# A change to a kernel

A Trainium2 kernel in raw Bass. Each change is traced through the code before it is run; then its result is given, and at the end why.

## The inputs

From the reference program:

~~~python
D_MODEL = 2048
BATCH = 1
SEQ = 512
DEPTH = 1
DEC_BATCH = 8
DEC_SEQ = 1
PAST_LEN = 4096
PAGE_SIZE = 128
D_HG = D_MODEL // 2
D_NSA = D_MODEL - D_HG
HG_DK = 128
HG_DV = 128
HG_HEADS = D_HG // HG_DK
HG_CHUNK = 32
NSA_DH = 64
NSA_HEADS = D_NSA // NSA_DH
NSA_KV_HEADS = 4
NSA_GROUP = NSA_HEADS // NSA_KV_HEADS
KV_DIM = NSA_KV_HEADS * NSA_DH
CMP_L = 32
CMP_D = 16
CMP_R = CMP_L // CMP_D
CMP_HID = 2 * NSA_DH
SLC_L = 64
N_SEL = 16
WINDOW = 512
SLC_QBLK = 16
WIN_QBLK = 128
D_IN = 4 * D_HG + 2 * D_NSA + 6 * KV_DIM + 3 * NSA_HEADS
ALPHA = (2.0 * DEPTH) ** 0.25
BETA = (8.0 * DEPTH) ** -0.25
LN_EPS = 1e-5
RMS_EPS = 1e-6
FORCED_SCORE = 1e4
kernel_name = 'hymba_hgrn2_nsa_decode_step'
_drawn_inputs = setup_inputs
def setup_inputs(seed: int = 0) -> dict:
    key = jax.random.key(seed)
    ks = jax.random.split(key, 16)
    nrm = jax.random.normal
    f32 = jnp.float32
    n_pages = PAST_LEN // PAGE_SIZE
    n_pool = (DEC_BATCH * n_pages * 5) // 4
    win_buf = min(WINDOW, PAST_LEN)
    x_prompt = nrm(ks[0], (BATCH, SEQ, D_MODEL), f32)
    x_sample = nrm(ks[1], (DEC_BATCH, DEC_SEQ, D_MODEL), f32)
    cache_kv = nrm(ks[2], (DEPTH, n_pool, PAGE_SIZE, 4, NSA_KV_HEADS, NSA_DH), f32)
    cache_win = nrm(ks[3], (DEPTH, DEC_BATCH, win_buf, 2, NSA_KV_HEADS, NSA_DH), f32)
    state_hgrn = 0.5 * nrm(ks[4], (DEPTH, DEC_BATCH, HG_HEADS, HG_DK, HG_DV), f32)
    page_table = jax.random.permutation(ks[5], n_pool)[:DEC_BATCH * n_pages].reshape(DEC_BATCH, n_pages).astype(jnp.int32)
    w_in = nrm(ks[6], (DEPTH, D_MODEL, D_IN), f32) * D_MODEL ** -0.5
    hg_lb = nrm(ks[7], (DEPTH + 1, D_HG), f32)
    hg_norm_g = 1.0 + 0.02 * nrm(ks[8], (DEPTH, D_HG), f32)
    cmp_w1 = nrm(ks[9], (DEPTH, 2, CMP_L, NSA_DH, CMP_HID), f32) * (CMP_L * NSA_DH) ** -0.5
    cmp_w2 = nrm(ks[10], (DEPTH, 2, CMP_HID, NSA_DH), f32) * CMP_HID ** -0.5
    cmp_pe = 0.5 * nrm(ks[11], (DEPTH, 2, CMP_L, NSA_DH), f32)
    w_out = nrm(ks[12], (DEPTH, D_MODEL, D_MODEL), f32) * (BETA * D_MODEL ** -0.5)
    ln_g = 1.0 + 0.02 * nrm(ks[13], (DEPTH, D_MODEL), f32)
    ln_b = 0.02 * nrm(ks[14], (DEPTH, D_MODEL), f32)
    return {'x_prompt': x_prompt, 'x_sample': x_sample, 'cache_kv': cache_kv, 'cache_win': cache_win,
            'state_hgrn': state_hgrn, 'page_table': page_table, 'w_in': w_in, 'hg_lb': hg_lb,
            'hg_norm_g': hg_norm_g, 'cmp_w1': cmp_w1, 'cmp_w2': cmp_w2, 'cmp_pe': cmp_pe,
            'w_out': w_out, 'ln_g': ln_g, 'ln_b': ln_b}
def setup_inputs(seed=0):
    import zlib
    import numpy as np
    out = dict(_drawn_inputs(seed))
    spreads = {}
    factors = {'cache_kv': 7.487, 'hg_norm_g': 8.0, 'ln_g': 2.755, 'ln_b': 2.788}
    for name, (base, spread) in spreads.items():
        noise = np.random.default_rng([zlib.crc32(name.encode()), seed]).standard_normal(out[name].shape)
        drawn = base * np.exp(spread * noise) if base else spread * noise
        out[name] = jnp.asarray(drawn.astype(out[name].dtype))
    for name, factor in factors.items():
        out[name] = (out[name] * factor).astype(out[name].dtype)
    return out
~~~

## The kernel

This version passes the check below. Parts that the changes do not touch are left out, as marked.

~~~python
from contextlib import ExitStack
import numpy as np
import concourse.bass as bass
from concourse import mybir
F32 = mybir.dt.float32
I32 = mybir.dt.int32
U32 = mybir.dt.uint32
ALU = mybir.AluOpType
ACT = mybir.ActivationFunctionType
AX_X = mybir.AxisListType.X
P = 128
D = 2048
# ... lines 13 to 19 left out
KVH, G, DH = 4, 4, 64
CL, CD = 32, 16
SL = 64
NSEL = 16
# ... lines 24 to 98 left out
    def sem(name):
        made.append(nc.alloc_semaphore(prefix + name))
        return made[-1]
    ctx.callback(release)
    return sem
class Leads:
    def __init__(self, *sems):
        self.sems = sems
    def give(self, eng):
        for s in self.sems:
            eng.sem_inc(s, 1)
    def after(self, eng, s, n):
        eng.wait_ge(s, n + any(s is x for x in self.sems))
def hgrn_phase(nc, io, keep):
# ... lines 113 to 115 left out
    with ExitStack() as ctx:
        sb = lambda name, shape, dt=F32: ctx.enter_context(nc.sbuf_tensor(name, shape, dt))
        ps = lambda name, shape: ctx.enter_context(nc.psum_tensor(name, shape, F32))
        sem = _semaphores(nc, ctx)
# ... lines 120 to 125 left out
        hp = sb("hp", [P, 4])
# ... lines 127 to 139 left out
        pj = [ps(f"pj{n}", [P, 2, 512]) for n in range(2)]
        lev = ps("lev", [P, NLEV, P])
        pO = ps("pO", [P, 512])
        pM = ps("pM", [P, NQT, P])
# ... lines 144 to 161 left out
        after = leads.after
# ... lines 163 to 219 left out
        def _(pe):
            def project(h, j, first, end):
                b = j % 2
                entry = isinstance(h, int) and h == 0 and j == 0
                if first == 0:
# ... lines 225 to 228 left out
                for k in range(first, end):
# ... lines 230 to 238 left out
            def turn_values(h):
# ... lines 240 to 245 left out
                nc.tensor.transpose(pO[0:NB, 0:P], hi[:, SEQ:T], ident).then_inc(s_t, 1)
# ... lines 247 to 269 left out
            def outputs(h):
                after(pe, s_e, h + 1)
                for c in range(NQT):
                    cols = slice(c * P, (c + 1) * P)
                    after(pe, at, 4 * h + c + 1)
                    nc.tensor.matmul(pO[:, cols], Vn[:, c, :], AT[:, c, :], start=True, stop=(c == 0))
                    if c:
                        after(pe, st, 4 * h + c)
                        after(pe, qa_r, h + 1)
                        nc.tensor.matmul(pO[:, cols], St[:, c - 1, :], qA[:, cols], start=False, stop=True)
# ... lines 280 to 332 left out
        def _(act):
            def empty(h, j, free=None):
# ... lines 335 to 337 left out
                nc.scalar.activation(raw[j][:].rearrange("p (a t) -> p a t", a=2), pj[j % 2][:, :, 0:TH],
                                     ACT.Copy).then_inc(evac, 1)
            def keep_strip(j):
                after(act, proj, 4 * HG + j + 1)
                nc.scalar.activation(keep["old"][:, j].rearrange("p (a t) -> p a t", a=2), pj[j % 2][:, :, 0:TH],
                                     ACT.Copy).then_inc(evac, 1)
            def first(h):
# ... lines 345 to 359 left out
            def values(h):
                after(act, v_t, h + 1)
                nc.scalar.activation(Vn[:], pM[:], ACT.Copy).then_inc(v_e, 1)
# ... lines 363 to 369 left out
            def decayed(h):
                after(act, kd_t, h + 1)
                nc.scalar.activation(kdn[:], pM[:], ACT.Copy).then_inc(kd_e, 1)
# ... lines 373 to 384 left out
            with act.Fori(0, HG - 1) as i:
                first(i)
# ... lines 387 to 396 left out
            first(h)
# ... lines 398 to 407 left out
        def _(v):
# ... lines 409 to 457 left out
            def decode_states(h):
                after(v, s_t, h + 1)
                nc.vector.tensor_copy(vrow[:], pO[0:NB, 0:P]).then_inc(s_e, 1)
# ... lines 461 to 485 left out
            def finish(h):
# ... lines 487 to 489 left out
                nc.vector.tensor_copy(osb[:, 0:SEQ], pO[:]).then_inc(o_c, 1)
# ... lines 491 to 510 left out
class Chain:
    def __init__(self, eng, sem, i, n, plain=None):
        self.eng, self.sem, self.start, self.n, self.k, self.plain = eng, sem, i * n, n, 0, plain
    def __call__(self, instruction, before_plain=False):
        instruction.then_inc(self.sem, 1)
        self.k += 1
        self.eng.wait_ge(self.sem, self.start + self.k)
        if before_plain:
            self.plain(self.eng)
    def end(self):
        assert self.k == self.n, self.k
def need(eng, sem, n):
    if n > 0:
        eng.wait_ge(sem, n)
def middle_phase(nc, io, keep):
# ... lines 526 to 551 left out
    with ExitStack() as ctx:
        sb = lambda name, shape, dt=F32: ctx.enter_context(nc.sbuf_tensor(name, shape, dt))
        ps = lambda name, shape: ctx.enter_context(nc.psum_tensor(name, shape, F32))
        sem = _semaphores(nc, ctx, "m_")
# ... lines 556 to 578 left out
        pj = ps("mpj", [P, 2, 512])
        pS = [ps(f"mpS{n}", [P, 2, 512]) for n in range(2)]
        pT, pO = ps("mpT", [P, 512]), ps("mpO", [P, 512])
# ... lines 582 to 606 left out
        def bank(s):
            return pS[0] if s < HEAD and s % 2 else pj
# ... lines 609 to 622 left out
        def _(sp):
# ... lines 624 to 626 left out
            def load(s):
                need(sp, proj, s - 1)
# ... lines 629 to 646 left out
        def _(pe):
            def project(s, a, b):
                if a == 0:
                    need(pe, w_in[s % 2], 16 * (s // 2 - 2))
                    need(pe, evac, before(s) + 1)
# ... lines 652 to 659 left out
            def page_rows():
                pe.wait_ge(pag_w, 1)
                nc.tensor.transpose(pS[1][:, 1, 400:400 + 2 * NB], pagw.rearrange("p g s -> p (g s)"),
                                    ident[0:2 * NB, 0:2 * NB]).then_inc(pag_t, 1)
            def turn(s):
                pe.wait_ge(evac, s + 1)
                need(pe, copied, s - 1)
                src, out = home(s), (pT, pO)[s % 2]
                for c in range(NQT):
                    mm = nc.tensor.transpose(out[:, c * P:(c + 1) * P], src[:, c * P:(c + 1) * P], ident)
                if s < NKV:
                    need(pe, new_c, s // 4)
                    mm = nc.tensor.transpose(pS[1][0:NB, 0, (s % 4) * P:(s % 4 + 1) * P], src[:, SEQ:T], ident)
                mm.then_inc(turned, 1)
            def hidden(kind):
# ... lines 675 to 678 left out
                out = pS[1][:, 1, 0:320].rearrange("p (a h n) -> p a h n", a=2, h=KVH + 1)
# ... lines 680 to 684 left out
            def compressed():
                pe.wait_ge(hs_r, 2)
                out = pS[1][:, 1]
# ... lines 688 to 695 left out
            def scores(U):
                i, hp, g, brs, qt = unit(U)
                if brs is None:
# ... lines 699 to 703 left out
                need(pe, p_e, U - 1)
                if brs is None:
                    for qr in range(NQT):
                        mm = nc.tensor.matmul(pS[U % 2][:, 0, 64 * qr:64 * qr + 64], q[i % 2][:, qr * P:(qr + 1) * P],
                                              kbd[:, hp].rearrange("p a n -> p (a n)"), start=True, stop=True)
                else:
                    n = (qt + 1) * P
                    for par in range(2):
                        rows = slice(par * DH, (par + 1) * DH)
                        mm = nc.tensor.matmul(pS[U % 2][:, par, 0:len(brs) * n], q[i % 2][rows, qt * P:(qt + 1) * P],
# ... lines 714 to 716 left out
            def turn_weights(U, par):
# ... lines 718 to 725 left out
                if par == 0:
                    need(pe, pe_v, U)
                else:
                    pe.wait_ge(pe_a, U + 1)
                if brs is None:
# ... lines 731 to 735 left out
            def values(U):
# ... lines 737 to 740 left out
                if br is None:
                    need(pe, fin, i)
                    for qr in range(NQT):
                        for par in range(2):
                            h = 2 * hp + par
                            mm = nc.tensor.matmul(pO[par * DH:(par + 1) * DH, qr * P:(qr + 1) * P],
                                                  vcm[:, qr, h * DH:(h + 1) * DH], PTc[:, par, :],
                                                  start=(qr == 0), stop=False)
                else:
                    for c in range(NQT):
                        for par in range(2):
                            a = ((2 * br + 3) * 2 + hp) * P + par * DH
                            mm = nc.tensor.matmul(pO[par * DH:(par + 1) * DH, c * P:SEQ], NV[:, c, a:a + DH],
# ... lines 754 to 786 left out
        def _(act):
            def empty(s):
# ... lines 789 to 794 left out
                nc.scalar.activation(home(s).rearrange("p (a t) -> p a t", a=2), bank(s)[:, :, 0:TH],
                                     ACT.Copy).then_inc(evac, 1)
# ... lines 797 to 802 left out
            def hidden():
                act.wait_ge(hid, 2)
                out = pS[1][:, 1, 0:320].rearrange("p (a h n) -> p a h n", a=2, h=KVH + 1)
# ... lines 806 to 808 left out
            def exps(U):
                i, hp, g, brs, qt = unit(U)
                act.wait_ge(nm_r, U + 1)
                if brs is None:
                    nc.scalar.activation(cs[:], cs[:], ACT.Exp, scale=SCALE).then_inc(p_e, 1)
                    return
                need(act, pt, 2 * (U - 2))
                out, src = spans(Pb[U % 3], brs, qt), spans(pS[U % 2], brs, qt)
                for par in range(2):
                    for r in range(len(brs)):
                        k = par * len(brs) + r
                        ins = nc.scalar.activation(out[:, par, r], src[:, par, r], ACT.Exp,
# ... lines 821 to 823 left out
            def empty_weights(U):
                i, hp, g, brs, qt = unit(U)
                act.wait_ge(pt, 2 * U + 1)
                need(act, pv, 3 * (i - 1) + (0 if brs is None else brs[-1] + 1) + 1)
                if brs is None:
                    nc.scalar.activation(PTc[:, 0, :], pT[:, 0:P], ACT.Copy).then_inc(pe_a, 1)
                else:
                    nc.scalar.activation(blocks(brs, 0, qt), pT[:, 0:len(brs) * (qt + 1) * P].rearrange(
                        "p (r c n) -> p r c n", r=len(brs), n=P), ACT.Copy).then_inc(pe_a, 1)
            def bend(i):
                act.wait_ge(evac, ng_strip(i) + 1)
                need(act, ng_r, i)
# ... lines 836 to 855 left out
        def _(pool):
# ... lines 857 to 871 left out
            def scale(U):
                i, hp, g, brs, qt = unit(U)
                pool.wait_ge(rd_r, U + 1)
                for par in range(2):
                    if brs is None:
# ... lines 877 to 899 left out
        def _(v):
# ... lines 901 to 903 left out
            def copy_rows(s):
                v.wait_ge(turned, s + 1)
                src = (pT, pO)[s % 2]
                V.tensor_copy(NV[:, :, s * P:(s + 1) * P], src[:].rearrange("p (c n) -> p c n", c=NQT)).then_inc(copied, 1)
                if s % 4 == 3:
                    V.tensor_copy(kvn[:, (s - 3) * P:(s + 1) * P], pS[1][0:NB, 0, :]).then_inc(new_c, 1)
            def hidden():
                out = pS[1][:, 1, 0:320].rearrange("p (a h n) -> p a h n", a=2, h=KVH + 1)
# ... lines 912 to 918 left out
            def compressed():
                v.wait_ge(kct, 1)
                out = pS[1][:, 1]
# ... lines 922 to 928 left out
            def top(U):
# ... lines 930 to 932 left out
                if brs is None:
                    need(v, pt, 2 * (U - NU + 1))
                    s3 = cs[:].rearrange("p a q n -> p (a q) n")[:, :, 0:PCMP]
                    V.tensor_tensor(cs[:, :, :, 0:PCMP],
                                    pS[b][:, 0, 0:256].rearrange("p (q a n) -> p a q n", q=NQT, a=2)[:, :, :, 0:PCMP],
# ... lines 938 to 945 left out
                R = len(brs)
                row = spans(pS[b], brs, qt)
# ... lines 948 to 954 left out
            def weigh(U):
# ... lines 956 to 958 left out
                if brs is None:
# ... lines 960 to 972 left out
                R = len(brs)
# ... lines 974 to 986 left out
            def empty_weights(U):
                i, hp, g, brs, qt = unit(U)
                v.wait_ge(pt, 2 * U + 2)
                need(v, pv, 3 * (i - 1) + (0 if brs is None else brs[-1] + 1) + 1)
                if brs is None:
# ... lines 992 to 998 left out
            def finish(i):
# ... lines 1000 to 1002 left out
                V.scalar_tensor_tensor(oT[:, HG + i, 0:SEQ], pO[:], 0.5, ng[i % 2][:, 0:SEQ], ALU.mult,
# ... lines 1004 to 1009 left out
            for s in range(NKV):
                copy_rows(s)
                if s == 2:
                    v.wait_ge(pag_t, 1)
                    V.tensor_scalar(pagf, pS[1][:, 1, 400:400 + 2 * NB], 2.0 * PAGE, const[:, C_SUB:C_SUB + 1],
# ... lines 1015 to 1043 left out
def decode_output_phase(nc, io, keep):
    const, oT, gS, qS, ngS = (keep[n] for n in ("const", "oT", "gS", "qS", "ngS"))
    w1, w2v, hb = (keep[n] for n in ("w1", "w2v", "hb"))
    R, RS = KVH * G, 32 + 2 * G
    NSLC = (NSEL - 1) * SL + 1
# ... lines 1049 to 1056 left out
    with ExitStack() as ctx:
        sb = lambda name, shape, dt=F32: ctx.enter_context(nc.sbuf_tensor(name, shape, dt))
        ps = lambda name, shape: ctx.enter_context(nc.psum_tensor(name, shape, F32))
        sem = _semaphores(nc, ctx, "d_")
# ... lines 1061 to 1071 left out
        pg, pn = sb("pg", [RS, NT * P]), sb("pn", [RS, 260])
        pw = pg[:, 0:WIN]
        PTc, PTg, PTw = sb("PTcd", [P, 2, R]), sb("PTg", [P, NT, R]), sb("PTw", [P, WIN // P, R])
        col = sb("col", [RS, 16])
        gP = sb("gP", [RS, 2, NB])
        acc, om = [sb(f"acc{n}", [R, KVH * DH]) for n in range(2)], sb("om", [P, KVH * DH])
        pc = om[0:RS]
        i4, i16 = sb("i4", [RS, NBLK]), sb("i16", [RS, NBLK])
        sc, sc2 = sb("sc", [KVH, NBLK]), i4[0:KVH]
        top8, idx8 = sb("top8", [KVH, NSEL]), sb("idx8", [KVH, NSEL], U32)
        idxf, base = sb("idxf", [KVH, NSEL]), sb("base", [KVH, NSEL])
        rb = sb("rb", [KVH, NB, NBLK])
        rhs = sb("rhs", [KVH, 2, KVH, NT])
# ... lines 1085 to 1094 stand in the diff
        z.append(KV[:].rearrange("p t h d -> p (t h d)")[:, 0:D])
        gb = w1[:].rearrange("p k n e -> p k (n e)")
        yq = Vg[0:NB].rearrange("p t h d -> p (t h d)").rearrange("p (q n) -> p q n", q=NQ4)
        ys = KgT[0:NB, 0, 0:512]
        flat = hs2[:].rearrange("p a h n -> p (a h n)")
        stats = flat[:, 0:5 * NC * 6].rearrange("p (t c s) -> p t c s", t=5, c=NC)
        mv = flat[:, 128:148].rearrange("p (t s) -> p t s", t=5)
        pages_in, rb_r = sem("pages_in"), sem("rb_r")
        gp, gp_r, ps_r, pw_r = sem("gp"), sem("gp_r"), sem("ps_r"), sem("pw_r")
        x_in = [[sem("x_in0a"), sem("x_in0b")], keep["x_in1"]]
# ... lines 1105 to 1111 stand in the diff
        q_r, cs, nm_c, e_c, pn_r, ptc_e, pv_c, acc_r = (
            sem(n) for n in ("q_r", "cs", "nm_c", "e_c", "pn_r", "ptc_e", "pv_c", "acc_r"))
        imp_r, imp, sc_r, rhs_r, ix, gi_r = (sem(n) for n in ("imp_r", "imp", "sc_r", "rhs_r", "ix", "gi_r"))
        ss, nm_s, e_s, sw, nm_w, e_w = (sem(n) for n in ("ss", "nm_s", "e_s", "sw", "nm_w", "e_w"))
        pts_e, ptw_e, pv_s, pv_w, om_r, c_done = (sem(n) for n in ("pts_e", "ptw_e", "pv_s", "pv_w", "om_r", "c_done"))
# ... lines 1117 to 1121 left out
        PIECES = {
            (0, 3): "second", (1, 3): "second", (2, 3): "second", (3, 3): "second",
            (0, 1): "queries", (0, 5): "scores", (0, 8): "weights", (0, 10): "turned", (0, 11): "sums",
            (0, 12): "first", (0, 13): "values", (0, 14): "slots", (0, 15): "acc", (1, 0): "bases", (1, 5): "rows",
# ... lines 1126 to 1144 left out
                g, p = (g - 1, p) if g else (3, p - 1)
                return (name, (g, p)) if 0 <= p < NB else None
            if name:
                b = p - (2 if name.isupper() else 1)
                return (name, b) if 0 <= b < NB and not (b == NB - 1 and name in LAST.values()) else None
# ... lines 1150 to 1174 stand in the diff
                    do["product"](p, g, n)
                    then = following(p, g)
                    if n < 8 and then:
                        do["turn"](*then, n)
                    it = piece(p, g, n)
                    if it and it[0] in do:
                        do[it[0]](it[1])
                do["end"](p, g)
        @block.sync
        def _(sp):
            sp.dma_start(pages, io["pages"].to_broadcast([KVH, NB * NPAGE])).then_inc(pages_in, 16)
            def window(b):
                need(sp, pv_w, b)
                need(sp, w_out, 16 * b)
# ... lines 1189 to 1194 left out
                sp.dma_start(Vg[SL:SL + 1, NT - 1].rearrange("p h d -> p (h d)"), new(768, 256)).then_inc(new_in, 16)
                sp.wait_ge(w_in, 64 * b + 64)
                sp.dma_start(io["win_sample"][b].rearrange("(p t) e -> p t e", p=P), Wt[:]).then_inc(w_out, 16)
            loads = (0, 0), (1, 1), (0, 2), (1, 3), (0, 0), (0, 1)
            def weights(i):
# ... lines 1200 to 1208 stand in the diff
            weights(0)
            window(NB - 2)
            read(NB - 1, 3)
            weights(1)
            for n in range(2):
# ... lines 1214 to 1236 left out
        def _(pool):
            pairs = cache.rearrange("g r (s d) -> (g r s) d", d=2 * KVH * DH)
            heads = cache.rearrange("g r (s d) -> (g r s) d", d=DH)
            for n in range(2):
                nc.gpsimd.memset(XT[n][:, :, :, HSUB:HSUB + 1], 0.0).then_inc(seam, 1)
            for n in range(2):
                nc.gpsimd.memset(qbd[n][:], 0.0).then_inc(init, 1)
            nc.gpsimd.memset(pn[:], 0.0).then_inc(init, 1)
# ... lines 1245 to 1253 stand in the diff
                        in_offset=bass.IndirectOffsetOnAxis(ap=row[:, 2 * b + half, r:r + 1], axis=0),
                    ).then_inc(x_in[half][part], 16)
            def chosen(b, q):
                if q == 0:
                    pool.wait_ge(gi_r, b + 1)
                if 4 * b + q:
                    pool.wait_ge(v_r, 4 * b + q)
                    pool.wait_ge(k_c, 4 * b + q)
                for t in (2 * q, 2 * q + 1):
                    n = P if t < NT - 1 else SL
                    for h in range(KVH):
                        a = h * NT + t
                        pool.indirect_dma_start(
                            out=KV[0:n, t - 2 * q, h, :], out_offset=None, in_=heads,
                            in_offset=bass.IndirectOffsetOnAxis(ap=gi[b % 2][0:n, a:a + 1], axis=0),
                        ).then_inc(g_in, 16)
            rows(0, 0, 0)
            rows(0, 0, 1)
            for p in range(NB + 1):
                for q in range(4):
                    if p + 1 < NB:
                        rows(p + 1, 1 - q // 2, q % 2)
                    if p:
                        chosen(p - 1, q)
        @block.tensor
        def _(pe):
            def free(key):
                bank, k = place[key]
                need(pe, ev[bank], emptied[key][0])
                return bank
            def turn(g, b, u):
                k, half = g % 2, half_of(g)
                a, hp, jg = u % 2, u // 2 % 2, u // 4
                if u % 4 == 0:
                    pe.wait_ge(x_in[half][jg], 128 * b + 128)
                bank = free((g, b, u))
                for j in range(4):
                    mm = nc.tensor.transpose(tb[bank][:, j * P:(j + 1) * P],
                                             X[half][:, 2 * (4 * jg + j) + a, (2 * k + hp) * P:(2 * k + hp + 1) * P],
                                             ident)
                mm.then_inc(tr[bank], 1)
            def product(p, g, n):
                if p >= NB:
                    output(4 * (p - NB) + g, n)
                    return
# ... lines 1299 to 1308 stand in the diff
                    need(pe, hs_r[g % 2], 2 * p + g // 2)
                r, jp = divmod(n, CD // 2)
                if (p, g, n) == (0, 0, CD // 2):
                    pe.wait_ge(seam, 2)
                mm = nc.tensor.matmul(pH[g % 2][:], w1[:, g % 2, n, :], XT[g % 2][:, jp, :, r:r + HSUB],
# ... lines 1314 to 1328 left out
            def output_rows(i):
                n, load = ((0, 2), (0, 3), (1, 2), (0, 4))[i]
                pe.wait_ge(wo_in[n], 16 * load)
                need(pe, yq_r, i)
                for k in range(KT):
                    q = k % NQ4
                    mm = nc.tensor.matmul(pS[32 * q:32 * q + NB, 0:512], oT[:, k, SEQ:T], wo[n][:, k, :],
                                          start=(k < NQ4), stop=(k >= KT - NQ4))
                mm.then_inc(yp_r, 1)
            def second(which):
                g, b = which
                pe.wait_ge(hs_r[g % 2], 2 * b + g // 2 + 1)
                need(pe, k2_e, 4 * b + g)
                need(pe, gi_r, b if g else b - 1)
                if g % 2 == 0:
                    for par in range(2):
                        mm = nc.tensor.matmul(pK[par * DH:(par + 1) * DH, 0:2 * HSUB], w2v[:, 0, :],
                                              hs[g % 2].rearrange("p (a b) n -> p a b n", b=2)[:, :, par, :],
                                              start=True, stop=True)
                else:
                    for h in range(KVH):
                        mm = nc.tensor.matmul(pK[:, h * DH:(h + 1) * DH], hs[g % 2][:, h, :], w2v[:, 1, :],
# ... lines 1351 to 1357 left out
            def scores(b):
                pe.wait_ge(k2_e, 4 * b + 4)
                pe.wait_ge(q_r, b + 1)
                scores_of(b, pK[:, 256:512], kcT, NCMP).then_inc(cs, 1)
            def turned(b):
                pe.wait_ge(pn_r, b + 1)
                bank = free(("turned", b))
                for nt in range(2):
                    n = min(P, NCMP - nt * P)
                    mm = nc.tensor.transpose(tb[bank][0:n, nt * 64:nt * 64 + RS], pn[:, 1 + nt * P:1 + nt * P + n],
                                             ident[0:RS, 0:RS])
                mm.then_inc(tr[bank], 1)
            def sums(b):
                pe.wait_ge(imp_r, b + 1)
                nc.tensor.matmul(pK[0:KVH, 0:NBLK], const[0:RS, C_GRP:C_GRP + KVH], i16[:],
                                 start=True, stop=True).then_inc(imp, 1)
            def values(b):
                pe.wait_ge(ptc_e, b + 1)
                pe.wait_ge(sc_r, b + 1)
                for nt in range(2):
                    n = min(P, NCMP - nt * P)
                    mm = nc.tensor.matmul(pK[0:R, 0:256], PTc[0:n, nt, :], vc[0:n, nt, :],
                                          start=(nt == 0), stop=(nt == 1))
                mm.then_inc(pv_c, 1)
            def rows(b):
# ... lines 1383 to 1385 left out
                for a in range(2):
                    mm = nc.tensor.matmul(pK[:, 256:256 + KVH * NT], const[0:KVH, C_HALF + a * P:C_HALF + (a + 1) * P],
                                          rhs[:, a].rearrange("p h t -> p (h t)"), start=(a == 0), stop=(a == 1))
                mm.then_inc(ix, 1)
            def keys(q):
                def do(b):
                    pe.wait_ge(k_c, 4 * b + q + 1)
                    bank = free((QUARTERS[q], b))
                    for hp in range(2):
                        for t in range(2):
                            n = SL if 2 * q + t == NT - 1 else P
                            j = 2 * hp + t
                            mm = nc.tensor.transpose(tb[bank][:, j * P:j * P + n],
                                                     Kc[0:n, t, 2 * hp:2 * hp + 2, :].rearrange("p h d -> p (h d)"),
                                                     ident[0:n, 0:n])
                    mm.then_inc(tr[bank], 1)
                return do
            def turned_in(key):
                bank, k = place[key]
                pe.wait_ge(ev[bank], emptied[key][1])
# ... lines 1406 to 1411 stand in the diff
            def newest(b, hp):
                if hp == 0:
                    pe.wait_ge(w_in, 64 * b + 64)
                bank = free((f"NEWEST{hp}", b))
                for j in range(4):
                    mm = nc.tensor.transpose(tb[bank][:, j * P:(j + 1) * P], Wt[:, j, hp * P:(hp + 1) * P], ident)
                mm.then_inc(tr[bank], 1)
            def newest_scores(b):
                for hp in range(2):
                    turned_in((f"NEWEST{hp}", b))
                pe.wait_ge(e_s, b + 1)
                scores_of(b, pS, KwT, WIN).then_inc(sw, 1)
            def chosen_turned(b):
                pe.wait_ge(ps_r, b + 1)
                bank = free(("TURNED", b))
                for t in range(NT):
                    n = min(P, NSLC - t * P)
                    mm = nc.tensor.transpose(tb[bank][0:n, t * 64:t * 64 + RS], pg[:, t * P:t * P + n],
                                             ident[0:RS, 0:RS])
                mm.then_inc(tr[bank], 1)
            def chosen_values(b):
# ... lines 1433 to 1435 left out
                need(pe, om_r, b)
                for t in range(NT):
                    n = min(P, NSLC - t * P)
                    q = t % 4
                    mm = nc.tensor.matmul(pO[32 * q:32 * q + R, 0:256], PTg[0:n, t, :],
                                          Vg[0:n, t].rearrange("p h d -> p (h d)"), start=(t < 4), stop=False)
                mm.then_inc(pv_s, 1)
            def newest_turned(b):
                pe.wait_ge(pw_r, b + 1)
                bank = free(("WTURNED", b))
                for t in range(WIN // P):
                    mm = nc.tensor.transpose(tb[bank][:, t * 64:t * 64 + RS], pw[:, t * P:(t + 1) * P],
                                             ident[0:RS, 0:RS])
                mm.then_inc(tr[bank], 1)
            def newest_values(b):
                pe.wait_ge(ptw_e, b + 1)
                for t in range(WIN // P):
                    mm = nc.tensor.matmul(pO[32 * t:32 * t + R, 0:256], PTw[:, t, :], Wt[:, t, 256:512],
                                          start=False, stop=True)
                mm.then_inc(pv_w, 1)
            def done(b):
                pe.wait_ge(om_r, b + 1)
                bank = free(("DONE", b))
                for hp in range(2):
                    mm = nc.tensor.matmul(tb[bank][:, hp * R:(hp + 1) * R], om[:, hp * P:(hp + 1) * P],
                                          const[:, C_FOLD:C_FOLD + R], start=True, stop=True)
                mm.then_inc(tr[bank], 1)
            for u in range(8):
                turn(0, 0, u)
            nc.tensor.matmul(pH[1][0:RS, 0:3 * NB], const[0:R, C_SEL:C_SEL + RS], gS[:].rearrange("p n b -> p (n b)"),
                             start=True, stop=True).then_inc(gp, 1)
            program(pe, {
                "product": product, "turn": turn, "end": lambda p, g: None, "second": second, "scores": scores,
                "turned": turned, "sums": sums, "values": values, "rows": rows,
                **{QUARTERS[q]: keys(q) for q in range(4)}, "SCORES": chosen_scores, "NEWEST0": lambda b: newest(b, 0),
                "NEWEST1": lambda b: newest(b, 1), "WSCORES": newest_scores, "TURNED": chosen_turned,
# ... lines 1472 to 1483 left out
        def empty(eng, g, b, u):
            par = 0 if eng is nc.vector else 1
            a, hp, jg = u % 2, u // 2 % 2, u // 4
            bank, k = place[(g, b, u)]
            copy = (lambda d, s: nc.vector.tensor_copy(d, s)) if par == 0 else (
                lambda d, s: nc.scalar.activation(d, s, ACT.Copy))
            if u == 0:
                need(eng, hid[g % 2], 2 * b + g // 2)
                if g >= 2:
                    own = XT[g % 2][:].rearrange("p j (a b) n -> p j a b n", b=2)[:, :, :, par, :]
                    copy(own[:, :, :, HSUB:HSUB + 1], own[:, :, :, 0:1]).then_inc(edge[par], 1)
                    eng.wait_ge(edge[par], 2 * b + g - 1)
            eng.wait_ge(tr[bank], k + 1)
            src = tb[bank][:].rearrange("p (j n) -> p j n", j=4)
            copy(XT[g % 2][a * DH:(a + 1) * DH, 4 * jg:4 * jg + 4, 2 * hp + par, 0:HSUB],
# ... lines 1499 to 1514 stand in the diff
                return lambda b: empty_keys(eng, (QUARTERS[q], b), KgT[:, :, a:a + m], m,
# ... lines 1516 to 1522 stand in the diff
            def end(p, g):
                if p >= NB:
                    return
                if (p, g) == (0, 0):
                    act.wait_ge(seam, 2)
                act.wait_ge(hid[g % 2], 2 * p + g // 2 + 1)
                need(act, k2_e, 4 * p + g - 1)
                A(hs[g % 2].rearrange("p a n -> p (a n)"), pH[g % 2][:], ACT.Sigmoid,
                  bias=hb[:, g % 2:g % 2 + 1]).then_inc(sgm[g % 2], 1)
            def scores(b):
                act.wait_ge(nm_c, b + 1)
                A(pc[:, 0:NCMP], pK[0:RS, 256:256 + NCMP], ACT.Exp, bias=col[:, 1:2], scale=SCALE,
                  accum_out=col[:, 2:3]).then_inc(e_c, 1)
            def chosen_scores(b):
                act.wait_ge(nm_s, b + 1)
                A(pg[:, 0:NSLC], pS[0:RS, 0:NSLC], ACT.Exp, bias=col[:, 4:5], scale=SCALE,
                  accum_out=col[:, 5:6]).then_inc(e_s, 1)
            def newest_scores(b):
                act.wait_ge(nm_w, b + 1)
                A(pw[:], pS[0:RS, 0:WIN], ACT.Exp, bias=col[:, 8:9], scale=SCALE,
                  accum_out=col[:, 9:10]).then_inc(e_w, 1)
            def fetch(q):
                def do(b):
                    act.wait_ge(g_in, 512 * b + 128 * (q + 1))
                    if 4 * b + q:
                        bank, k = place[QUARTERS[q - 1], b if q else b - 1]
                        act.wait_ge(tr[bank], k + 1)
                    A(Kc[:], KV[:, :, :, 0:DH], ACT.Copy).then_inc(k_c, 1)
                return do
            def gather(i):
                act.wait_ge(yp_r, i + 1)
                need(act, ys_r, i)
                for q in range(NQ4):
                    ins = A(yq[:, q, :], pS[32 * q:32 * q + NB, 0:512], ACT.Copy)
# ... lines 1557 to 1578 left out
        def _(v):
# ... lines 1580 to 1589 left out
            def second(which):
                g, b = which
                v.wait_ge(k2, 4 * b + g + 1)
                half = half_of(g)
                if g % 2 == 0:
                    V.tensor_copy(kcT[:, :, half * HSUB:(half + 1) * HSUB],
                                  pK[:, 0:2 * HSUB].rearrange("p (a n) -> p a n", a=2)).then_inc(k2_e, 1)
                else:
                    V.tensor_copy(vc[:, half, :], pK[:, 0:KVH * DH]).then_inc(k2_e, 1)
            def packed(t):
                return t.rearrange("p t (h r) -> p t h r", h=2)
            def picked(bank, n, t, m):
                return tb[bank][0:n, t * 64:(t + m) * 64].rearrange("p (t h r) -> p t h r", h=2, r=32)[:, :, :, 0:2 * G]
# ... lines 1603 to 1610 left out
            def scores(b):
                c = chains["b", b] = Chain(v, bchain, b, 12)
                v.wait_ge(cs, b + 1)
                c(V.tensor_reduce(col[:, 0:1], pK[0:RS, 256:256 + NCMP], AX_X, ALU.max))
# ... lines 1615 to 1625 left out
            def turned(b):
                bank, k = place["turned", b]
                v.wait_ge(tr[bank], k + 1)
# ... lines 1629 to 1631 left out
                v.sem_inc(ev[bank], 1)
            def sums(b):
                c = chains["b", b]
                v.wait_ge(imp, b + 1)
                V.tensor_copy(sc[:, 1:NBLK - 1], pK[0:KVH, 1:NBLK - 1]).then_inc(sc_r, 1)
                v.wait_ge(sc_r, b + 1)
                c(V.max(top8[:, 0:8], sc[:]))
            def first(b):
# ... lines 1640 to 1647 left out
            def weigh(b):
                v.wait_ge(pv_c, b + 1)
                V.tensor_scalar(acc[b % 2][:], pK[0:R, 0:256], gS[:, 0, b:b + 1], None, ALU.mult).then_inc(acc_r, 1)
# ... lines 1651 to 1655 left out
            def bases(b):
# ... lines 1657 to 1659 left out
                for a in range(2):
                    half = base[:].rearrange("p (t a) -> p a t", a=2)[:, a:a + 1, :]
                    ins = V.tensor_tensor(rhs[:, a], half.to_broadcast([KVH, KVH, NT]),
# ... lines 1663 to 1665 left out
            def rows(b):
# ... lines 1667 to 1669 left out
                V.tensor_tensor(gi[b % 2][:], pK[:, 256:256 + KVH * NT], const[:, C_ROW:C_ROW + KVH * NT],
                                ALU.add).then_inc(gi_r, 1)
            def fetch(q):
                def do(b):
                    v.wait_ge(g_in, 512 * b + 128 * (q + 1))
                    need(v, pv_s, b)
                    if q < 3:
                        V.tensor_copy(Vg[:, 2 * q:2 * q + 2], KV[:, :, :, RUN - DH:RUN]).then_inc(v_r, 1)
                    else:
                        V.tensor_copy(Vg[:, NT - 2], KV[:, 0, :, RUN - DH:RUN])
                        V.tensor_copy(Vg[0:SL, NT - 1], KV[0:SL, 1, :, RUN - DH:RUN]).then_inc(v_r, 1)
                        need(v, sw, b)
                        V.tensor_copy(KgT[:, :, NSLC - 1:NSLC], keep["ksS"][:, :, b:b + 1]).then_inc(kn_r, 1)
                return do
            def chosen_scores(b):
                c = chains["c", b] = Chain(v, cchain, b, 7)
                v.wait_ge(ss, b + 1)
                c(V.tensor_reduce(col[:, 3:4], pS[0:RS, 0:NSLC], AX_X, ALU.max))
                V.tensor_scalar(col[:, 4:5], col[:, 3:4], -SCALE, None, ALU.mult).then_inc(nm_s, 1)
            def newest_scores(b):
                c = chains["c", b]
                v.wait_ge(sw, b + 1)
                c(V.tensor_reduce(col[:, 7:8], pS[0:RS, 0:WIN], AX_X, ALU.max))
                V.tensor_scalar(col[:, 8:9], col[:, 7:8], -SCALE, None, ALU.mult).then_inc(nm_w, 1)
            def chosen_turned(b):
                bank, k = place["TURNED", b]
                v.wait_ge(tr[bank], k + 1)
# ... lines 1697 to 1699 left out
                v.sem_inc(ev[bank], 1)
            def newest_turned(b):
                bank, k = place["WTURNED", b]
                v.wait_ge(tr[bank], k + 1)
                V.tensor_copy(packed(PTw[:]), picked(bank, P, 0, WIN // P)).then_inc(ptw_e, 1)
                v.wait_ge(ptw_e, b + 1)
                v.sem_inc(ev[bank], 1)
            def chosen_scaled(b):
# ... lines 1708 to 1711 left out
                V.tensor_scalar(pg[:, 0:NSLC], pg[:, 0:NSLC], col[:, 5:6], None, ALU.mult).then_inc(ps_r, 1)
# ... lines 1713 to 1718 left out
            def add_up(b):
# ... lines 1720 to 1722 left out
                c(V.tensor_copy(om[:], pO[:, 0:256]))
                V.tensor_tensor(om[0:R], om[0:R], acc[b % 2][:], ALU.add).then_inc(om_r, 1)
            def done(b):
                chains["c", b].end()
                bank, k = place["DONE", b]
                v.wait_ge(tr[bank], k + 1)
                for hp in range(2):
                    for par in range(2):
                        d, a = slice(par * DH, (par + 1) * DH), hp * R + (2 * hp + par) * G
                        V.tensor_tensor(oT[d, HG + hp * G:HG + (hp + 1) * G, SEQ + b:SEQ + b + 1],
                                        tb[bank][d, a:a + G].unsqueeze(2), ngS[d, hp * G:(hp + 1) * G, b:b + 1],
                                        ALU.mult).then_inc(c_done, 1)
                v.wait_ge(c_done, 4 * b + 4)
                v.sem_inc(ev[bank], 1)
# ... lines 1737 to 1755 left out
            def norm(n, t, m):
# ... lines 1757 to 1759 left out
                V.scalar_tensor_tensor(z[t][0:m], z[t][0:m], mv[0:m, t, 0:1], gb[0:m, 0], ALU.subtract,
                                       ALU.mult).then_inc(cg_r, 1)
                v.wait_ge(cg_r, n + 1)
                v.wait_ge(rs_r, n + 1)
                V.scalar_tensor_tensor(z[t][0:m], z[t][0:m], mv[0:m, t, 3:4], gb[0:m, 1], ALU.mult,
# ... lines 1765 to 1773 stand in the diff
            v.wait_ge(pages_in, 16)
            r3 = rb[:].rearrange("p b (g a) -> p (b g) a", a=2)
            for a in range(2):
                ins = V.tensor_scalar(r3[:, :, a:a + 1], pages.unsqueeze(2), float(PAGE), float(SL * a),
                                      ALU.mult, ALU.add)
# ... lines 1779 to 1785 stand in the diff
                "sums": sums, "first": first, "values": values, "acc": weigh, "slots": slots, "bases": bases,
                "rows": rows, "SCORES": chosen_scores, "WSCORES": newest_scores, "TURNED": chosen_turned,
                "WTURNED": newest_turned, "SCALE": chosen_scaled,
                "WSCALE": newest_scaled, "SUM": add_up, "DONE": done, **{FETCH[q]: fetch(q) for q in range(4)}, **key_pieces(V)})
            v.wait_ge(gb_in, 16)
# ... lines 1791 to 1848 left out
def kernel(x_prompt, x_sample, cache_kv, cache_win, state_hgrn, page_table, w_in, hg_lb, hg_norm_g,
# ... lines 1850 to 1884 left out
    arrays = {n: np.ascontiguousarray(a) for n, a in arrays.items()}
    io = {n: nc.dram_tensor("d_" + n, a.shape, mybir.dt.from_np(a.dtype), kind="ExternalInput").ap()
          for n, a in arrays.items()}
    io |= {n: nc.dram_tensor("d_" + n, s, F32, kind="ExternalOutput").ap() for n, s in outs.items()}
    io["new_rows"] = nc.dram_tensor("new_rows", (NB, 6 * KVH * DH), F32, kind="Internal").ap()
    build(nc, io)
    got = run_bass_kernel_spmd(nc, [{"d_" + n: a for n, a in arrays.items()}], core_ids=[0]).results[0]
# ... lines 1892 to 1897 left out
~~~

## The check

Each version is built for the chip and then run in the instruction-level simulator with its race detector on. The run must end, and the outputs must be finite and agree with the reference within bounds. A version can fail by a data race, a semaphore race, a deadlock, NaN or inf, wrong values, a read of memory that it has not written, or a refusal by the build. The simulator fills memory that was never written with NaN and refuses most reads of bytes that still belong to an earlier tile.

## Change 1, to the kernel above

~~~diff
--- before.py
+++ after.py
@@ -1085,10 +1085,10 @@
         gi = [sb(f"gi{n}", [P, KVH * NT], I32) for n in range(2)]
         row = keep["row"]
         pages = pg[0:KVH, 0:NB * NPAGE].bitcast(I32)
-        tb = [ps(f"dtb{n}", [P, 512]) for n in range(2)]
+        tb = [ps(f"dtb{n}", [P, 512]) for n in range(3)]
         pH = [ps(f"dpH{n}", [P, 512]) for n in range(2)]
-        pK, pO = ps("dpK", [P, 512]), ps("dpO", [P, 512])
-        pS = ps("dpS", [P, 1024])
+        pK, pS = ps("dpK", [P, 512]), ps("dpS", [P, 1024])
+        pO = pS[:, 512:1024]
         oh = pg[0:KVH].rearrange("p (s j) -> p s j", s=NSEL)
         wo = X[1], X[0]
         z = [XT[n // 2][:].rearrange("p j h n -> p (j h n)")[:, (n % 2) * D:(n % 2 + 1) * D] for n in range(NQT)]
@@ -1105,7 +1105,7 @@
         edge = [sem("edge0"), sem("edge1")]
         w_in, w_out, new_in = sem("w_in"), sem("w_out"), sem("new_in")
         g_in, v_r, k_c, kn_r = sem("g_in"), sem("v_r"), sem("k_c"), sem("kn_r")
-        tr, ev = [sem("tr0"), sem("tr1")], [sem("ev0"), sem("ev1")]
+        tr, ev = ([sem(f"{n}{b}") for b in range(3)] for n in ("tr", "ev"))
         hid, sgm, hs_r = ([sem(f"{n}{b}") for b in range(2)] for n in ("hid", "sgm", "hs"))
         k2, k2_e = sem("k2"), sem("k2_e")
         init, seam, bchain, cchain = (sem(n) for n in ("init", "seam", "bchain", "cchain"))
@@ -1150,25 +1150,30 @@
         def following(p, g):
             g, p = (g + 1, p) if g < 3 else (0, p + 1)
             return (g, p) if p < NB else None
-        place, had, counts, emptied = {}, [0, 0], [0, 0], {}
-        def put(key, bank):
+        place, had, counts, emptied = {}, [0, 0, 0], [0, 0, 0], {}
+        def put(key):
+            bank = sum(had) % 3
             n = 2 if len(key) == 3 else 1
             place[key], emptied[key] = (bank, had[bank]), (counts[bank], counts[bank] + n)
             had[bank] += 1
             counts[bank] += n
+        def turned_by(g, b):
+            return {place[(g, b, u)][0]: place[(g, b, u)][1] + 1 for u in range(8)}.items()
+        def emptied_by(g, b):
+            return {place[(g, b, u)][0]: emptied[(g, b, u)][1] for u in range(8)}.items()
         FETCH = "fetch0", "fetch1", "FETCH2", "FETCH3"
         QUARTERS = "keys0", "keys1", "KEYS2", "KEYS3"
         TURNS = ("turned", *QUARTERS, "NEWEST0", "NEWEST1", "TURNED", "WTURNED", "DONE")
         for u in range(8):
-            put((0, 0, u), u % 2)
+            put((0, 0, u))
         for p, g in PASSES:
             for n in range(NS):
                 then = following(p, g)
                 if n < 8 and then:
-                    put((*then, n), n % 2)
+                    put((*then, n))
                 it = piece(p, g, n)
                 if it and it[0] in TURNS:
-                    put(it, (n + 1) % 2 if n < 8 and then else (n // 2 + 1) % 2)
+                    put(it)
         def program(eng, do):
             for p, g in PASSES:
                 for n in range(NS):
@@ -1200,9 +1205,8 @@
                 n, c = loads[i]
                 sp.dma_start(wo[n][:], io["w_out"][c]).then_inc(wo_in[n], 16)
             def read(b, g):
-                for u in (6, 7):
-                    bank, k = place[(g, b, u)]
-                    sp.wait_ge(tr[bank], k + 1)
+                for bank, k in turned_by(g, b):
+                    sp.wait_ge(tr[bank], k)
             for b in range(NB - 2):
                 window(b)
             read(NB - 1, 1)
@@ -1245,9 +1249,8 @@
             nc.gpsimd.memset(sc[:], FORCED).then_inc(init, 1)
             def rows(b, half, part):
                 if b and part == 0:
-                    for u in (6, 7):
-                        bank, k = place[(3 - 2 * half, b - 1, u)]
-                        pool.wait_ge(tr[bank], k + 1)
+                    for bank, k in turned_by(3 - 2 * half, b - 1):
+                        pool.wait_ge(tr[bank], k)
                 for r in range(8 * part, 8 * part + 8):
                     pool.indirect_dma_start(
                         out=X[half][:, r, :], out_offset=None, in_=pairs,
@@ -1299,10 +1302,9 @@
                 if n == 0:
                     if (p, g) == (0, 1):
                         pe.wait_ge(gp_r, 1)
-                        pe.wait_ge(init, 7)
-                    for u in (6, 7):
-                        bank, k = place[(g, p, u)]
-                        pe.wait_ge(ev[bank], emptied[(g, p, u)][1])
+                        pe.wait_ge(init, 6)
+                    for bank, k in emptied_by(g, p):
+                        pe.wait_ge(ev[bank], k)
                     if g >= 2:
                         for a in range(2):
                             pe.wait_ge(edge[a], 2 * p + g - 1)
@@ -1406,6 +1408,7 @@
             def chosen_scores(b):
                 turned_in((QUARTERS[3], b))
                 pe.wait_ge(kn_r, b + 1)
+                need(pe, om_r, b)
                 need(pe, e_w, b)
                 scores_of(b, pS, KgT, 512)
                 scores_of(b, pS, KgT, NSLC - 512, 512).then_inc(ss, 1)
@@ -1499,16 +1502,14 @@
                  src[par * DH:(par + 1) * DH]).then_inc(ev[bank], 1)
         def empty_keys(eng, key, dst, m, free_of=None):
             bank, k = place[key]
-            if bank != (0 if eng is nc.vector else 1):
-                return
             eng.wait_ge(tr[bank], k + 1)
             if free_of:
                 eng.wait_ge(*free_of)
             src = tb[bank][:, 0:m] if m == WIN else tb[bank][:].rearrange("p (a n) -> p a n", a=2)[:, :, 0:m]
-            if bank == 0:
-                nc.vector.tensor_copy(dst, src).then_inc(ev[0], 1)
+            if eng is nc.vector:
+                nc.vector.tensor_copy(dst, src).then_inc(ev[bank], 1)
             else:
-                nc.scalar.activation(dst, src, ACT.Copy).then_inc(ev[1], 1)
+                nc.scalar.activation(dst, src, ACT.Copy).then_inc(ev[bank], 1)
         def key_pieces(eng):
             def chosen(q):
                 a, m = q * 2 * P, 2 * P if q < 3 else P + SL
@@ -1516,7 +1517,8 @@
                                             ((ss, sw)[q // 2], b) if b else None)
             def newest(hp):
                 return lambda b: empty_keys(eng, (f"NEWEST{hp}", b), KwT[:, hp, :], WIN, (ss, b + 1))
-            return {**{QUARTERS[q]: chosen(q) for q in range(4)}, **{f"NEWEST{hp}": newest(hp) for hp in range(2)}}
+            first, n = (0, 1) if eng is nc.vector else (2, 0)
+            return {**{QUARTERS[q]: chosen(q) for q in range(first, first + 2)}, f"NEWEST{n}": newest(n)}
         @block.scalar
         def _(act):
             A = nc.scalar.activation
@@ -1765,9 +1767,8 @@
                                        ALU.add).then_inc(z_r, 1)
             for u in range(8):
                 empty(V, 0, 0, u)
-            V.memset(pS[0:RS, 0:NSLC], 0.0).then_inc(init, 1)
+            V.memset(pS[:, 0:NSLC], 0.0).then_inc(init, 1)
             V.memset(pK[0:RS, 256:512], 0.0).then_inc(init, 1)
-            V.memset(pO[:, 0:256], 0.0).then_inc(init, 1)
             v.wait_ge(gp, 1)
             V.tensor_copy(gP[:].rearrange("p n b -> p (n b)"), pH[1][0:RS, NB:3 * NB]).then_inc(gp_r, 1)
             v.wait_ge(gp_r, 1)
@@ -1779,7 +1780,7 @@
             ins.then_inc(rb_r, 1)
             v.wait_ge(rb_r, 1)
             v.wait_ge(seam, 2)
-            v.wait_ge(init, 7)
+            v.wait_ge(init, 6)
             program(v, {
                 "product": lambda p, g, n: None, "turn": lambda g, b, u: empty(V, g, b, u), "end": end,
                 "second": second, "queries": queries, "scores": scores, "weights": weights, "turned": turned,
~~~

### Trace

1. Hunks in order.
- 1085: `tb` goes from 2 to 3 banks. The separate `pO` bank goes; `pO = pS[:, 512:1024]`.
- 1105: `tr` and `ev` get three semaphores each.
- 1150: `put` takes `bank = sum(had) % 3`; `turned_by` and `emptied_by` are new.
- 1200, 1245, 1299: waits on u = 6, 7 become waits on the last turn of each bank. `init` 7 becomes 6.
- 1406: `need(pe, om_r, b)` is added in `chosen_scores`.
- 1499, 1516: key emptying is split by name: vector takes quarters 0, 1 and NEWEST1, scalar takes 2, 3 and NEWEST0.
- 1765, 1779: `pS` is zeroed on all 128 partitions, the `pO` memset goes, `init` becomes 6.

2. PSUM space. Before: tb 2, pH 2, pK 1, pO 1, pS 2 = 8 banks. After: tb 3, pH 2, pK 1, pS 2 = 8 banks. The Trainium skill's page on PSUM gives 8 banks of 2 KiB per partition, so all are used and none is exceeded. `pO` columns 0:256 are `pS` columns 512:768, within the second bank. `pO` is now an AP; the printed uses only slice it.

3. `init`. Pool gives two for `qbd`, one for `pn`, one for `sc`: 4. Vector now gives `pS` and `pK`: 2. The sum of 6 equals both changed waits. A wait on 7 in an omitted line cannot be seen.

4. Placement. The first eight turns get banks 0,1,2,0,1,2,0,1, so `had` is [3,3,2] and `counts` [6,6,4]. `emptied_by(0, 0)` keeps the last u per bank: u=6 in bank 0 (value 6), u=7 in bank 1 (6), u=5 in bank 2 (4). Each of these turns is emptied with two increments, one from each engine, so the values are met exactly. `turned_by(0, 0)` gives tr 3, 3, 2; the `+ 1` is inside it, and the callers dropped theirs. In a middle pass, a piece at n < 8 follows the turn of that n and takes the next bank in the rotation, so later u shift. The dict still ends with the largest count of each bank, because values on one bank only rise. If a bank had no turn, it simply would not appear. The `program` loop does product, turn, piece, the order of the `put` loop, so the numbers follow the PE's order through the last pass as well.

5. Can different increments meet an `ev` wait? Scalar and vector both increment `ev[bank]`. `free` waits for `emptied[key][0]`, the whole count of earlier keys on that bank, before the transposes whose `tr` lets the next emptier start. So only one key's increments are pending on a bank, and each wait asks for all of them. For `len(key) == 3` that is two, otherwise one. This closes on `need(pe, ev[bank], emptied[key][0])`.

6. Does each key get exactly one emptier? `key_pieces` on vector yields range(0,2) plus NEWEST1; on scalar range(2,4) plus NEWEST0. That is six names, each once, matching n = 1 in `put`. The vector's merge `**key_pieces(V)` is printed; scalar's is in omitted lines. "turned", "TURNED", "WTURNED" and "DONE" are emptied by vector with `ev[bank]` taken from `place`, valid for three banks.

7. Does `chosen_scores` see all four quarters when only `turned_in((QUARTERS[3], b))` is awaited? Quarters 0 and 1 carry lowercase names and come a pass earlier; at least one pass's eight turns follow, and `free` on those banks includes the keys' counts. Quarter 2 is emptied by scalar before quarter 3, also by scalar. The skill's TensorE page calls the scalar engine's queue strict FIFO. The slots of KEYS2, KEYS3 and SCORES are in omitted lines; any turn reusing quarter 2's bank between would close it through `free`. With the old two-bank layout the same single wait was used, which does not by itself prove the new one. A small residue stays.

8. The aliased bank, batch b. `scores_of(b, pS, KgT, NSLC - 512, 512)` writes columns 512 to 960. Vector's maximum reads them, then scalar's Exp reads them and raises `e_s`. `chosen_values` overwrites columns 512:768. It reads `PTg`, whose copy needs `TURNED`, which waits `ps_r`, given after `pg` is scaled, and that data comes from the Exp. Its own first waits are omitted, but `chosen_turned` on PE waits `ps_r` before it. Thus both earlier reads are over before the first overwriting matmul.

9. Does something clear the accumulation between `chosen_values` and `newest_values`? The former has `start=(t < 4)`, one start in each quadrant; the latter has `start=False`. The matmul between that touches `pS` is WSCORES, columns 0:512, the other bank. The skill says a starting matmul clears only its own 2 KiB bank in its quadrants, so bits in the second bank survive. PE writing bank 1 while scalar or vector reads bank 0 is also no collision.

10. Next batch. `chosen_scores(b+1)` waits `om_r` at b+1, given by `add_up(b)` after `c(V.tensor_copy(om[:], pO[:, 0:256]))` was itself awaited. So the read of `pO` precedes the new scores. `need` skips b = 0. Is there a cycle? Vector's `cchain` counts 7 per batch, and `chosen_scores` of b+1 waits 7(b+1)+1, so `add_up(b)` must already precede it in vector's program, which all engines share. `add_up(b)` needs only PE work of batch b. No cycle appears.

11. Stale contents. `add_up` reads all 128 partitions. Rows 32q to 32q+15 are written by the values; the rest needs finite data. `V.memset(pS[:, 0:NSLC], 0.0)` covers columns 512:768 on all rows. Score rows appear to be 0:8 and 32:40 (`picked` keeps `0:2 * G` of 32), though `scores_of` is omitted; these get overwritten by values. Conversely the Exp over `pS[0:RS]` now reads rows 8 to 15 of columns 512:768 holding the previous batch's sums. They are finite, each row subtracts its own maximum, and `picked` drops those columns after the transpose. No NaN follows.

12. Output rows: `pS[32 * q:32 * q + NB, 0:512]` stays in bank 0, apart from `pO`. The body of `output` is omitted.

13. Key overwrites. `KgT` writes by either engine keep `free_of`: ss b for quarters 0 and 1, sw b for 2 and 3; NEWEST keeps ss b+1. These waits hold whichever engine runs them, and `turned_in` for both NEWEST keys precedes WSCORES. Quarter 3 covers columns 768 to 959; vector's column 960 is separate.

14. `X` reuse: `rows` and `read` wait on the last turn per bank, and PE matmuls complete in order, so all eight turns have read `X`.

15. Weighing: no certain fault found. The riskiest new access is the next batch's scores overwriting `pO` in `pS`'s second bank; `need(pe, om_r, b)` closes it. The residue is a possible race over quarter 2, or an omitted use of `init`, `pO` or two banks. The forecast is a pass.

Verdict before the run: it passes the check (chance of passing: 83 in 100).

### Result

The version passed the check. It also gave the right result on a Trainium2 chip.

## Why change 1 passed

A near version failed with a data race:

~~~text
RaceCondition: Single-core race (core 0)
WRITE(dpS) without proper synchronization with prior op WRITE(dpS) which is DVE instruction #921, but this WRITE is only synchronized with DVE instructions through #917.
Prior Instruction I-11049 : DVE Memset out=[dt.float32@dpS_set:[[1024, 40], [1, 961]]] mode=Const constant=0  update:S[d_init]++1
Current Instruction I-11051 : DVE Memset out=[dt.float32@dpS_set+512:[[1024, 128], [1, 256]]] mode=Const constant=0  update:S[d_init]++1
~~~

From that version to this one:

~~~diff
--- before.py
+++ after.py
@@ -1303,5 +1303,5 @@
                     if (p, g) == (0, 1):
                         pe.wait_ge(gp_r, 1)
-                        pe.wait_ge(init, 7)
+                        pe.wait_ge(init, 6)
                     for bank, k in emptied_by(g, p):
                         pe.wait_ge(ev[bank], k)
@@ -1768,7 +1768,6 @@
             for u in range(8):
                 empty(V, 0, 0, u)
-            V.memset(pS[0:RS, 0:NSLC], 0.0).then_inc(init, 1)
+            V.memset(pS[:, 0:NSLC], 0.0).then_inc(init, 1)
             V.memset(pK[0:RS, 256:512], 0.0).then_inc(init, 1)
-            V.memset(pO[:, 0:256], 0.0).then_inc(init, 1)
             v.wait_ge(gp, 1)
             V.tensor_copy(gP[:].rearrange("p n b -> p (n b)"), pH[1][0:RS, NB:3 * NB]).then_inc(gp_r, 1)
@@ -1782,5 +1781,5 @@
             v.wait_ge(rb_r, 1)
             v.wait_ge(seam, 2)
-            v.wait_ge(init, 7)
+            v.wait_ge(init, 6)
             program(v, {
                 "product": lambda p, g, n: None, "turn": lambda g, b, u: empty(V, g, b, u), "end": end,
~~~

The easiest break was the clearing. The change lays `pO` over `pS[:, 512:1024]`, so memsets that used to clear separate tensors could now overlap.

The near version kept both `V.memset(pS[0:RS, 0:NSLC], 0.0)` and `V.memset(pO[:, 0:256], 0.0)`. Its message prints them as 40 rows of 961 columns, and as 128 rows of 256 columns at `dpS_set+512`. They share rows 0 to 39, columns 512 to 767. Both run on the Vector engine with nothing waiting between them: the second is synchronized only through #917, and the first is #921. The message therefore supplies the rule: overlapping writes by two Vector instructions still need a synchronization. The Vector page's warning about unsynchronized neighbours is measured for read-after-write, not for this pair.

This version has a single `V.memset(pS[:, 0:NSLC], 0.0)`, which still clears all 128 rows that `add_up` reads. With one increment gone, both `init` waits drop to 6: four from Pool, two from Vector.

Later reuse of the bank is ordered by `need(pe, om_r, b)` before new scores. On the way back, `chosen_values` follows `ps_r` through `PTg`, after Vector's maximum and the Exp.

The trace in hindsight. Steps 8 to 10 carried the later reuse. Steps 3 and 11 counted `init` and found the merged memset's coverage, but never asked whether separate overlapping clears would race, which is what the near run shows.

Step 7 is false for the last batch: "at least one pass's eight turns follow". By the printed rules its lowercase pieces run at p = NB unless the left-out `LAST` table moves them. `following` returns None there, so no turns follow. Quarter 0 closes otherwise: its bank is reused by the third later `put`, KEYS3 at the latest, whose `free` waits. Quarter 1's bank may be reused only after KEYS3. For it the printed link is `pe.wait_ge(kn_r, b + 1)`, whose increment Vector gives in `fetch(3)`, which by the names comes after quarter 1's copy, though the last batch's slots are left out.

Step 7's doubt about quarter 2 rested on left-out slots; no race was reported there. `scores_of`, `output` and scalar's piece table also stayed unseen. The pass removes the doubt about an unseen wait of 7.

To carry over. When a PSUM tensor becomes a slice of another, check that initial clears which formerly hit separate tensors do not now overlap unsynchronized on one engine, and recount the waits on their semaphore.
